# FFN up-projection: the running sum for one value quadrant is carried in PSUM bank 2 instead of SBUF, with the final scaled copy on the Scalar engine; two SBUF tensors change position

A Trainium2 kernel in raw Bass, reviewed for correctness before it was run.

## The reference

~~~python
import jax, jax.numpy as jnp
from jax import lax
import numpy as np
D_MODEL = 2048
BATCH = 1
SEQ = 256
DEPTH = 1
HEAD_DIM = 128
N_HEADS_FOX = 8
N_HEADS_DIL = 8
DIL_PATTERNS = ((128, 1), (512, 4), (2048, 16))
Q_BLOCK = 128
D_FF = 5632
CONV_WIDTH = 3
EPS = 1e-6
NEG_INF = -1e30
W_FOX = N_HEADS_FOX * HEAD_DIM
W_DIL = N_HEADS_DIL * HEAD_DIM
IN_SPLITS = (W_FOX, W_FOX, W_FOX, N_HEADS_FOX, W_DIL, W_DIL, W_DIL, D_MODEL, D_MODEL)
IN_COLS = sum(IN_SPLITS)
kernel_name = "hybrid_fox_dilated_convffn"
def rms_norm(x, g):
    xf = x.astype(jnp.float32)
    y = xf * lax.rsqrt(jnp.mean(xf * xf, axis=-1, keepdims=True) + EPS)
    return (y * g.astype(jnp.float32)).astype(x.dtype)
def alibi_slopes(n_heads):
    return jnp.asarray(2.0 ** (-8.0 * np.arange(1, n_heads + 1) / n_heads), dtype=jnp.float32)
def split_heads(a, n_heads):
    b, s, _ = a.shape
    return a.reshape(b, s, n_heads, HEAD_DIM).transpose(0, 2, 1, 3)
def merge_heads(a):
    b, h, s, d = a.shape
    return a.transpose(0, 2, 1, 3).reshape(b, s, h * d)
def fox_attention(q, k, v, log_f):
    b, h, s, d = q.shape
    nb = s // Q_BLOCK
    scale = 1.0 / np.sqrt(d)
    c = jnp.cumsum(log_f, axis=-1)
    qb = q.reshape(b, h, nb, Q_BLOCK, d).transpose(2, 0, 1, 3, 4)
    cb = c.reshape(b, h, nb, Q_BLOCK).transpose(2, 0, 1, 3)
    kpos = jnp.arange(s)
    def block(args):
        n, qn, cn = args
        sc = jnp.einsum('bhqd,bhkd->bhqk', qn, k) * scale
        sc = sc + cn[..., :, None] - c[:, :, None, :]
        qpos = n * Q_BLOCK + jnp.arange(Q_BLOCK)
        sc = jnp.where(kpos[None, :] <= qpos[:, None], sc, NEG_INF)
        p = jax.nn.softmax(sc, axis=-1)
        return jnp.einsum('bhqk,bhkd->bhqd', p, v)
    o = lax.map(block, (jnp.arange(nb), qb, cb))
    return o.transpose(1, 2, 0, 3, 4).reshape(b, h, s, d)
def dilated_pattern(q, k, v, slopes, window, dil):
    b, h, s, d = q.shape
    steps = window // dil
    L = s // dil
    nb = -(-L // steps)
    Lp = nb * steps
    scale = 1.0 / np.sqrt(d)
    def to_sub(a):
        return a.reshape(b, h, L, dil, d).transpose(0, 1, 3, 2, 4)
    qs = jnp.pad(to_sub(q), ((0, 0), (0, 0), (0, 0), (0, Lp - L), (0, 0)))
    qb = qs.reshape(b, h, dil, nb, steps, d)
    def band(a):
        ap = jnp.pad(to_sub(a), ((0, 0), (0, 0), (0, 0), (steps, Lp - L), (0, 0)))
        prev = ap[:, :, :, :Lp].reshape(b, h, dil, nb, steps, d)
        cur = ap[:, :, :, steps:].reshape(b, h, dil, nb, steps, d)
        return jnp.concatenate([prev, cur], axis=4)
    kb, vb = band(k), band(v)
    sc = jnp.einsum('bhrnqd,bhrnkd->bhrnqk', qb, kb) * scale
    i = jnp.arange(steps)[:, None]
    j = jnp.arange(2 * steps)[None, :]
    dist = i + steps - j
    ksub = jnp.arange(nb)[:, None, None] * steps + j[None] - steps
    valid = (dist >= 0) & (dist <= steps) & (ksub >= 0)
    penalty = slopes[None, :, None, None, None, None] * (dil * dist).astype(jnp.float32)
    sc = jnp.where(valid, sc - penalty, NEG_INF)
    m = jnp.max(sc, axis=-1, keepdims=True)
    e = jnp.exp(sc - m)
    den = jnp.sum(e, axis=-1)
    o = jnp.einsum('bhrnqk,bhrnkd->bhrnqd', e, vb) / den[..., None]
    lse = m[..., 0] + jnp.log(den)
    def from_sub(a, tail):
        a = a.reshape((b, h, dil, Lp) + tail)[:, :, :, :L]
        perm = (0, 1, 3, 2) + tuple(range(4, 4 + len(tail)))
        return a.transpose(perm).reshape((b, h, s) + tail)
    return from_sub(o, (d,)), from_sub(lse, ())
def dilated_attention(q, k, v, slopes):
    outs, lses = [], []
    for window, dil in DIL_PATTERNS:
        o, l = dilated_pattern(q, k, v, slopes, window, dil)
        outs.append(o)
        lses.append(l)
    o = jnp.stack(outs, axis=0)
    w = jax.nn.softmax(jnp.stack(lses, axis=0), axis=0)
    return jnp.sum(w[..., None] * o, axis=0)
def qk_norm(a, g):
    af = a.astype(jnp.float32)
    af = af * lax.rsqrt(jnp.mean(af * af, axis=-1, keepdims=True) + EPS)
    return af * g.astype(jnp.float32)[None, :, None, :]
def setup_inputs(seed: int = 0) -> dict:
    key = jax.random.key(seed)
    ks = jax.random.split(key, 20)
    f32 = jnp.float32
    def nrm(k, shape, scale):
        return jax.random.normal(k, shape, f32) * scale
    return {
        "x": jax.random.normal(ks[0], (BATCH, SEQ, D_MODEL), f32),
        "g_attn": 1.0 + nrm(ks[1], (DEPTH, D_MODEL), 0.02),
        "w_in": nrm(ks[2], (DEPTH, D_MODEL, IN_COLS), D_MODEL ** -0.5),
        "b_forget": 3.0 + nrm(ks[3], (DEPTH, N_HEADS_FOX), 0.5),
        "g_q_fox": 1.0 + nrm(ks[4], (DEPTH, N_HEADS_FOX, HEAD_DIM), 0.02),
        "g_k_fox": 1.0 + nrm(ks[5], (DEPTH, N_HEADS_FOX, HEAD_DIM), 0.02),
        "g_q_dil": 1.0 + nrm(ks[6], (DEPTH, N_HEADS_DIL, HEAD_DIM), 0.02),
        "g_k_dil": 1.0 + nrm(ks[7], (DEPTH, N_HEADS_DIL, HEAD_DIM), 0.02),
        "w_br_fox": nrm(ks[8], (DEPTH, W_FOX, D_MODEL), W_FOX ** -0.5),
        "w_br_dil": nrm(ks[9], (DEPTH, W_DIL, D_MODEL), W_DIL ** -0.5),
        "w_out": nrm(ks[10], (DEPTH, D_MODEL, D_MODEL), D_MODEL ** -0.5),
        "g_ffn": 1.0 + nrm(ks[11], (DEPTH, D_MODEL), 0.02),
        "w_up": nrm(ks[12], (DEPTH, D_MODEL, 2 * D_FF), D_MODEL ** -0.5),
        "w_conv": nrm(ks[13], (DEPTH, CONV_WIDTH, 2 * D_FF), CONV_WIDTH ** -0.5),
        "b_conv": nrm(ks[14], (DEPTH, 2 * D_FF), 0.02),
        "w_down": nrm(ks[15], (DEPTH, D_FF, D_MODEL), D_FF ** -0.5),
    }
def reference(x, g_attn, w_in, b_forget, g_q_fox, g_k_fox, g_q_dil, g_k_dil,
              w_br_fox, w_br_dil, w_out, g_ffn, w_up, w_conv, b_conv, w_down):
    b, s, _ = x.shape
    offs = np.cumsum(IN_SPLITS)[:-1].tolist()
    slopes = alibi_slopes(N_HEADS_DIL)
    for l in range(DEPTH):
        h = rms_norm(x, g_attn[l])
        proj = h @ w_in[l]
        qa, ka, va, fa, qb, kb, vb, ga, gb = jnp.split(proj, offs, axis=-1)
        q_a = qk_norm(split_heads(qa, N_HEADS_FOX), g_q_fox[l])
        k_a = qk_norm(split_heads(ka, N_HEADS_FOX), g_k_fox[l])
        v_a = split_heads(va, N_HEADS_FOX).astype(jnp.float32)
        log_f = jax.nn.log_sigmoid((fa + b_forget[l]).astype(jnp.float32)).transpose(0, 2, 1)
        o_a = merge_heads(fox_attention(q_a, k_a, v_a, log_f)).astype(x.dtype)
        q_b = qk_norm(split_heads(qb, N_HEADS_DIL), g_q_dil[l])
        k_b = qk_norm(split_heads(kb, N_HEADS_DIL), g_k_dil[l])
        v_b = split_heads(vb, N_HEADS_DIL).astype(jnp.float32)
        o_b = merge_heads(dilated_attention(q_b, k_b, v_b, slopes)).astype(x.dtype)
        merged = jax.nn.sigmoid(ga) * (o_a @ w_br_fox[l]) + jax.nn.sigmoid(gb) * (o_b @ w_br_dil[l])
        x = x + merged @ w_out[l]
        h = rms_norm(x, g_ffn[l])
        u = h @ w_up[l]
        up = jnp.pad(u, ((0, 0), (CONV_WIDTH - 1, 0), (0, 0)))
        wc = w_conv[l]
        conv = sum(wc[t] * up[:, t:t + s] for t in range(CONV_WIDTH)) + b_conv[l]
        gate, val = jnp.split(conv, 2, axis=-1)
        x = x + (jax.nn.silu(gate) * val) @ w_down[l]
    return x
_drawn_inputs = setup_inputs
def setup_inputs(seed=0):
    import zlib
    import numpy as np
    out = dict(_drawn_inputs(seed))
    spreads = {}
    factors = {'g_attn': 6.108,
     'g_q_fox': 8.0,
     'g_k_fox': 8.0,
     'g_q_dil': 8.0,
     'g_k_dil': 8.0,
     'g_ffn': 3.962,
     'b_conv': 3.969}
    for name, (base, spread) in spreads.items():
        noise = np.random.default_rng([zlib.crc32(name.encode()), seed]).standard_normal(out[name].shape)
        drawn = base * np.exp(spread * noise) if base else spread * noise
        out[name] = __import__('jax').numpy.asarray(drawn.astype(out[name].dtype))
    for name, factor in factors.items():
        out[name] = (out[name] * factor).astype(out[name].dtype)
    return out
~~~

## The kernel before

This version passed the check below.

Parts that the change does not touch are left out, as marked.

~~~python
import numpy as np
from contextlib import ExitStack
import concourse.bass as bass
from concourse import mybir
P = 128
SEQ = 256
RT = SEQ // P
DM = 2048
HD = 128
NHEADS = 16
D_FF = 5632
NB = 512
KU = 2
UNIT = KU * NB
UPR = 8
KT = DM // P
RAW_SLOTS = 4
EPS = 1e-6
NEG = -1e30
GROUPS = 4
X_SLOTS = (5, 7)
WARM_UP = 9
BLOCKS = D_FF // NB
CT = NB // P
RING = 6
QU = 2
HK = KU * QU
GATE_UNIT = 24
PAIRS = 7
QK = 3
PLAIN = UPR - 2 * QU
LATE = 4
STEPS = ("P3", "P1", "P7", "P6", "P5", "P2", "P4")
QX = QU + 1
FULL = 2
def quarters(i):
    return QX if i >= FULL else QU
def plain_units(i):
    return UPR - 2 * quarters(i)
def first_pair(q):
# ... lines 41 to 56 left out
GATES = gate_units()
GATE_LOADS = [unit for unit in GATES if unit[0] != "H"]
GATE_LOAD_AT = {unit: k for k, unit in enumerate(GATE_LOADS)}
GATE_AT = {unit: GATE_UNIT + n for n, unit in enumerate(GATES)}
BR_UNIT = GATE_UNIT + len(GATES)
OUT_UNIT = BR_UNIT + 4 * UPR
FF_UNIT = OUT_UNIT + 3 * UPR
GATE_PARTS = ("P3", "P5", "P6")
# ... lines 65 to 80 left out
SCORES_AT = {("H", "P1", 1): 0, ("G", 0, 3): 1, ("G", 1, 3): 2, ("V", 3): 3}
TURN_AT = {("G", 0, 2): 0, ("H", "P4", 1): 1, ("V", 2): 2, ("V", 6): 3}
VALUES_AT = {("G", 0, 3): 0, ("G", 1, 3): 1, ("V", 3): 2, ("V", 7): 3}
ROWS_AT = {("V", 3): (0, 0), ("V", 4): (0, 1), ("V", 6): (1, 0), ("V", 7): (1, 1)}
# ... lines 85 to 88 left out
HEAD_UNITS = [(0, 0), (1, 0), (0, 1), (1, 1)] + [(R, u) for R in range(3) for u in range(UPR) if u > 1 or R == 2]
HEAD_AT = {unit: n for n, unit in enumerate(HEAD_UNITS)}
ROUND_BANKS = ((2, 3), (0, 1), (2, 3))
OUT_BANKS = ((6, 7), (1, 3), (0, 2))
def ffn_units():
    units = []
    for i in range(BLOCKS):
# ... lines 96 to 108 left out
        if i == 0:
            units += product("P3") + out(0) + product("P1") + out(1) + product("P7") + out(2)
            units += product("P6") + out(3, 4, 5, 6, 7) + product("P5")
            units += plain(1, 0, 1, 2, 3) + product("P2") + product("P4")
            units += plain(0, 0, 1) + product("P3", 1) + plain(0, 2, 3)
            continue
        if i < FULL:
            units += product("P1") + product("P7") + product("P6") + product("P5")
            units += plain(1, 0, 1, 2, 3) + down(0) + product("P2") + down(1) + product("P4")
            units += plain(0, 0) + down(2) + plain(0, 1, 2) + down(3) + plain(0, 3)
            continue
        units += product("P3") + down(4) + product("P1") + some("P7", 0, 1) + down(5) + some("P7", 2)
        units += product("P6") + down(6) + product("P5") + down(7) + plain(1, 0, 1) + down(0) + down(1)
        units += some("P2", 0, 1) + some("P4", 0, 1) + some("P2", 2) + some("P4", 2)
        units += plain(0, 0) + down(2) + plain(0, 1) + down(3)
    units += [("D", BLOCKS - 2, u) for u in range(LATE - 1, UPR)]
    units += [("D", BLOCKS - 1, u) for u in range(UPR)]
    return units
FFN = ffn_units()
AT = {unit: FF_UNIT + m for m, unit in enumerate(FFN)}
UNITS = FF_UNIT + len(FFN)
LOADS = [unit for unit in FFN if unit[0] != "S"]
LOAD_AT = {unit: m for m, unit in enumerate(LOADS)}
WIDE_AT = 18
FIRST_SLOTS = (8, 9, 0, 1, 2, 3)
MORE_SLOTS = (6, 5)
NARROW_AT = WIDE_AT + 8
SLOTS = 10
SHIFTED = (12, 13, 14, 15)
def slot_of(k):
    if k < WIDE_AT:
        return FIRST_SLOTS[k % 6]
    m = (k - WIDE_AT) % 8
    return (MORE_SLOTS + FIRST_SLOTS)[m] if k < NARROW_AT or m else 4
def next_in_slot(k):
    return next((m for m in range(k + 1, len(LOADS)) if slot_of(m) == slot_of(k)), len(LOADS))
# ... lines 145 to 147 left out
def sums_before(i):
    return QU * PAIRS + sum(quarters(b) for b in range(i))
X_PLAIN = WIDE_AT + MORE_SLOTS.index(6)
PART_AT = {name: n + 1 for n, name in enumerate(STEPS)}
FA_COL = 3 * 1024
DIL_COL = FA_COL + 8
GATE_COL = DIL_COL + 3 * 1024
S_ID = 0
S_GATT = S_ID + P
S_GFFN = S_GATT + KT
S_GQK = S_GFFN + KT
S_MHALF = S_GQK + 32
S_SEL = S_MHALF + 8
S_WC = S_SEL + 8
S_BC = S_WC + 3 * 88
S_BF = S_BC + 88
S_SLOPE = S_BF + 8
S_N = S_SLOPE + 8
WF_PAD = P - 16
C_U = 0
C_M = C_U + P
C_MASK = C_M + P
C_ND = C_MASK + 3 * P
C_CNT = C_ND + 3 * P
C_N = C_CNT + 3 * P
def decoder_layer(nc, x, x_t, smalls, consts, w_in, w_fox, w_dil, w_out, w_up, w_down, decay_dram, out):
    f32 = mybir.dt.float32
    f32r = mybir.dt.float32r
    ALU = mybir.AluOpType
    ACT = mybir.ActivationFunctionType
    AX = mybir.AxisListType
    def rows_of(w):
        return w.rearrange("(k p) n -> p k n", p=P)
    x_rows = x.rearrange("b (r p) n -> p (b r) n", p=P)
    out_rows = out.rearrange("b (r p) n -> p (b r) n", p=P)
    w_in_v, w_fox_v, w_dil_v = rows_of(w_in), rows_of(w_fox), rows_of(w_dil)
    w_out_v = rows_of(w_out)
    ctx = ExitStack()
    with ctx:
        def sb(name, shape, dt=f32):
            return ctx.enter_context(nc.sbuf_tensor(name, shape, dt))
        def sem(name):
            return ctx.enter_context(nc.semaphore(name))
        consts_sb = sb("consts_sb", [P, C_N])
        st = sb("st", [P, 96])
        raw = sb("raw", [P, RAW_SLOTS, UNIT])
        raw_x = sb("raw_x", [P, QU, UNIT])
        raw_y = sb("raw_y", [P, QU, UNIT])
        w_hi = sb("w_hi", [P, RING, KU, NB], f32r)
        w_lo = sb("w_lo", [P, RING, KU, NB], f32r)
        act_a = sb("actA", [P, KT * 2 * SEQ], f32r)
        act_b = sb("actB", [P, KT * 2 * SEQ], f32r)
        actA = act_a[:, :].rearrange("p (k s) -> p k s", s=2 * SEQ)
        actB = act_b[:, :].rearrange("p (k s) -> p k s", s=2 * SEQ)
        parts_b = act_b[:, 0:4 * HK * 2 * P].rearrange("p (b k s) -> p b k s", b=4, s=2 * P)
        parts_a = act_a[:, 0:4 * HK * 2 * P].rearrange("p (b k s) -> p b k s", b=4, s=2 * P)
        own_parts = sb("own_parts", [P, 2 * HK * 2 * P], f32r)
        work = sb("work", [P, 8192])
        odd = sb("odd", [P, 3072])
        tmp = sb("tmp", [P, RT, NB])
        softmax = sb("softmax", [P, 9 * P])
        prob, prob_t, prep = softmax[:, 0:3 * P], softmax[:, 3 * P:6 * P], softmax[:, 6 * P:9 * P]
        smalls_sb = sb("smalls_sb", [P, S_N])
        wf = sb("wf", [P, 2 * SEQ], f32r)
        acc = ctx.enter_context(nc.psum_tensor("acc", [P, 8, 512], f32))
        bank = [acc[:, i, :] for i in range(8)]
        ident = smalls_sb[:, S_ID:S_ID + P]
        upper = consts_sb[:, C_U:C_U + P]
        upper_ones = consts_sb[:, C_U:C_U + 2 * P]
        mask = consts_sb[:, C_MASK:C_MASK + 3 * P]
        neg_dist = consts_sb[:, C_ND:C_ND + 3 * P]
        count = consts_sb[:, C_CNT:C_CNT + 3 * P]
        mhalf = smalls_sb[:, S_MHALF:S_MHALF + 8]
        xr = work[:, 4096:8192].rearrange("p (r n) -> p r n", r=RT)
        xt = work[:, 0:4096].rearrange("p (k s) -> p k s", k=KT)
        ga = work[:, 0:4096].rearrange("p (r n) -> p r n", r=RT)
        gb = work[:, 4096:8192].rearrange("p (r n) -> p r n", r=RT)
        wf_raw = odd[:, 0:128].rearrange("p (k n) -> p k n", k=KT)
        wf_k = wf[:, 0:16 * KT].rearrange("p (k c n) -> p k c n", k=KT, c=2)
        forget = odd[:, 128:128 + 3 * 16].rearrange("p (a n) -> p a n", a=3)
        fa_t = odd[0:16, 256:768]
        heads = (work, odd)
        def q_of(g):
            return heads[g % 2][:, 0:1024].rearrange("p (j s) -> p j s", j=4)
        def k_of(g):
            return heads[g % 2][:, 1024:2048].rearrange("p (j s) -> p j s", j=4)
        def v_of(g):
            return heads[g % 2][:, 2048:3072].rearrange("p (r n) -> p r n", r=RT)
        x2t = work[:, 0:4096].rearrange("p (k s) -> p k s", k=KT)
# ... lines 237 to 243 left out
        def gate_part(name, kt):
# ... lines 245 to 247 left out
            if name in ("P1", "P7"):
                part = own[:, ("P1", "P7").index(name), kt, :]
                return part[:, 0:P], part[:, P:2 * P]
            at, r = {"P2": (HK + kt, 0), "P4": (HK + kt, 1)}[name]
            return actA[:, at, r * P:r * P + P], actA[:, at, SEQ + r * P:SEQ + r * P + P]
        def gate_quarter(at, r, half):
# ... lines 254 to 285 left out
        a12, a22 = x2t[:, HK:2 * HK, 0:P], x2t[:, HK:2 * HK, P:SEQ]
        fp32_part = {"P1": a11, "P2": a12, "P4": a22, "P5": sum_at(0), "P6": sum_at(1), "P7": sum_at(2),
                     "P3": sum_at(3)}
        m11, m21 = x2t[:, 8:10, 0:P], x2t[:, 8:10, P:SEQ]
        m12, m22 = x2t[:, 10:12, 0:P], x2t[:, 10:12, P:SEQ]
        def more_sum(m):
            return odd[:, UNIT + m * KU * P:UNIT + (m + 1) * KU * P].rearrange("p (k s) -> p k s", k=KU)
        fp32_more = {"P1": m11, "P2": m12, "P4": m22, "P5": more_sum(0), "P6": more_sum(1), "P7": more_sum(2),
                     "P3": more_sum(3)}
        raw_at = [raw[:, s, :] for s in range(RAW_SLOTS)] + [
# ... lines 296 to 364 left out
        def _(sp):
# ... lines 366 to 489 left out
            for n, unit in enumerate(FFN, FF_UNIT):
# ... lines 491 to 510 left out
                elif name == "P2" and i + 1 < BLOCKS:
# ... lines 512 to 519 left out
                    if i == FULL - 1 and q == QU - 1:
                        sp.wait_ge(lo_done, AT[LOADS[X_PLAIN]])
                        load_b11(FULL, QU)
                elif name == "P4" and i + 1 < BLOCKS:
# ... lines 524 to 535 left out
        def _(pe):
# ... lines 537 to 551 left out
            def plain_unit(n, act, kts, o0, o1, u0_wait):
# ... lines 553 to 566 left out
                mm.then_inc(used, 1)
            def product_unit(n, name, q, o, first, last):
                pe.wait_ge(lo_done, n)
                s = n % RING
# ... lines 571 to 836 left out
            def turn_val(i):
                pe.wait_ge(c11_done, i + 1)
                pe.wait_ge(c21_done, i + 1)
                pe.wait_ge(conv_done, 2 * i + 1)
                turn_up(val, val_ready)
            def turn_gate(i):
                pe.wait_ge(c12_done, i + 1)
                pe.wait_ge(c22_done, i + 1)
                if i:
                    pe.wait_ge(conv_done, 2 * i)
                else:
                    pe.wait_ge(x2t_done, KT)
                turn_up(gate, gate_ready)
            def product(n, i, name, q):
                if q == 0:
                    if name == "P3" and i:
                        pe.wait_ge(c12_done, i)
                    elif name == "P3":
                        pe.wait_ge(x2_done, 2)
                    elif name == "P1" and i:
                        pe.wait_ge(u1_copied, i)
                    elif name == "P1":
                        pe.wait_ge(x2_done, 3)
                    elif name == "P7" and i:
                        pe.wait_ge(c21_done, i)
                    elif name == "P6":
                        pe.wait_ge(p1_copied, i + 1)
                    elif name == "P5":
                        pe.wait_ge(v_copied, i + 1)
                    elif name == "P2" and i:
                        pe.wait_ge(c11_done, i)
                    elif name == "P4":
                        pe.wait_ge(c22_done, i + 1)
                    if i == 0:
                        pe.wait_ge(part_lo, PART_AT[name])
                if i == FULL and q == QU:
                    pe.wait_ge(more_lo, PART_AT[name])
                o = bank[{"P3": 1, "P1": 0, "P7": 3, "P6": 0, "P5": 0, "P2": 2, "P4": 3}[name]][:, :]
                product_unit(n, name, q, o, q == 0 and name in ("P3", "P1", "P7", "P2"), q == quarters(i) - 1)
            def plain_up(n, i, side, j):
                if i == 0 and side == 1 and j % 2 == 0:
                    pe.wait_ge(plain_lo, j // 2 + 1)
                kt = KU * (2 * quarters(i) + j)
                o0, o1 = (bank[1], bank[0]) if side else (bank[2], bank[3])
                act = actA if kt < 3 * CT else actB
                plain_unit(n, act, (kt, kt + 1), o0[:, :], o1[:, :], i + 1 if side and j == 0 else 0)
            def down_pair(i, c):
                at = 4 * (i - BLOCKS + 2) + c
                pairs = {2: (0, 1), 3: (2, 3), 4: (5, 6), 5: (0, 1), 6: (2, 3), 7: (4, 7)}.get(at, (5, 6))
                return bank[pairs[0]], bank[pairs[1]]
            def down_unit(n, i, u):
                c = u // 2
                if u == 0:
                    pe.wait_ge(a_lo, i + 1)
                if u % 2 == 0:
                    if i == BLOCKS - 2 and c == 2:
                        pe.wait_ge(c12_done, BLOCKS)
                        pe.wait_ge(u1_copied, BLOCKS)
                    elif i == BLOCKS - 2 and c == 3:
                        pe.wait_ge(c21_done, BLOCKS)
                    elif i == BLOCKS - 1 and c < 3:
                        pe.wait_ge(d_added, 8 * i - 4 + 2 * c)
                    elif i == BLOCKS - 1:
                        pe.wait_ge(conv_done, 2 * BLOCKS)
                    elif i or c:
                        pe.wait_ge(d_added, 8 * i + 2 * c)
                last = i == BLOCKS - 1 and u == UPR - 1
# ... lines 904 to 931 left out
        def _(act):
            def high(n):
                if n >= UNITS:
                    return
                if GATE_UNIT <= n < BR_UNIT and GATES[n - GATE_UNIT][0] == "H":
                    _, c, name, q = GATES[n - GATE_UNIT]
                    src = raw_x[:, q, :] if name in ("P1", "P5", "P2") else raw_y[:, q, :]
                    if name == "P1":
                        act.wait_ge(x_loaded[q], 16 * (2 * c + 1))
                    elif name == "P5":
                        act.wait_ge(x_summed[q], 16 * (c + 1))
                    elif name == "P2":
                        act.wait_ge(x_loaded[q], 16 * (2 * c + 2))
                    elif name == "P3":
# ... lines 946 to 1020 left out
            def x2t_copy(c, banks):
                for b in range(2):
                    act.wait_ge(x2t_ready, 2 * c + b + 1)
                    for j in range(2):
                        kt = 4 * c + 2 * b + j
                        nc.scalar.activation(x2t[:, kt, :], banks[b][:, j * SEQ:(j + 1) * SEQ], ACT.Copy,
                                             scale=smalls_sb[:, S_GFFN + kt:S_GFFN + kt + 1]).then_inc(x2t_done, 1)
            def part_high(name):
                if name == "P1":
# ... lines 1030 to 1035 left out
                if at >= 0:
                    act.wait_ge(used, AT["O", 3, at] + 1)
                nc.scalar.activation(part_of(name)[:, :, 0:P], fp32_part[name], ACT.Copy,
                                     scale=-1.0 if name == "P1" else 1.0).then_inc(part_hi, 1)
            def plain_high(c):
                act.wait_ge(x2t_done, 4 * (c + 1))
                to = actB if c == 3 else actA
                if c == 2:
                    act.wait_ge(used, AT["O", 3, 5] + 1)
                nc.scalar.activation(to[:, 4 * c:4 * c + 4, 0:SEQ], x2t[:, 4 * c:4 * c + 4, :], ACT.Copy)\
                    .then_inc(plain_hi, 1)
            def more_high(name):
# ... lines 1048 to 1050 left out
                nc.scalar.activation(more_of(name)[:, :, 0:P], fp32_more[name], ACT.Copy,
                                     scale=-1.0 if name == "P1" else 1.0).then_inc(more_hi, 1)
            act.dma_start(smalls_sb[:, S_GATT:S_GFFN], smalls[:, S_GATT:S_GFFN]).then_inc(gains_in, 16)
            act.wait_ge(warm, 1)
            nc.scalar.activation(st[:, 90:91], st[:, 91:92], ACT.Square).then_inc(warm, 1)
            def scaled_high(u):
                act.wait_ge(xt_in[u], 16)
                for kt in (KU * u, KU * u + 1):
                    nc.scalar.activation(actA[:, kt, 0:SEQ], xt[:, kt, :], ACT.Copy,
                                         scale=smalls_sb[:, S_GATT + kt:S_GATT + kt + 1]).then_inc(h_hi, 1)
            for kt in range(KU):
                act.wait_ge((first_tile, w_loaded[0])[kt], 16)
# ... lines 1063 to 1067 left out
                nc.scalar.activation(actA[:, kt, 0:SEQ], xt[:, kt, :], ACT.Copy,
                                     scale=smalls_sb[:, S_GATT + kt:S_GATT + kt + 1]).then_inc(h_hi, 1)
            act.wait_ge(second_tile, 16)
            nc.scalar.activation(w_hi[:, 1, 0, :], raw[:, 1, 0:NB], ACT.Copy).then_inc(tile_high, 1)
# ... lines 1072 to 1099 left out
            for slot in range(3 * UPR):
# ... lines 1101 to 1105 left out
                if slot in (8, 15, 23):
                    R = (8, 15, 23).index(slot)
# ... lines 1108 to 1144 left out
                if slot == 10:
                    act.dma_start(consts_sb[:, :], consts).then_inc(consts_in, 16)
                if slot == 16:
                    act.wait_ge(fa_ready, 1)
# ... lines 1149 to 1159 left out
                if slot == 21:
                    act.wait_ge(decay_summed, 1)
                    nc.scalar.activation(decay, bank[5][0:8, 0:SEQ], ACT.Copy, scale=-1.0).then_inc(decay_out, 1)
                    act.wait_ge(decay_out, 1)
                    act.dma_start(decay_dram, decay).then_inc(decay_kept, 16)
            def gate_sum(n, unit):
                c = unit[1]
                if unit == ("H", c, "P1", QU - 1):
                    act.wait_ge(used, n + 1)
                    if 0 < c <= QK:
                        act.wait_ge(qkt_ready, 4 * (c + 1))
                    nc.scalar.activation(pair_sum(c, 0, 0), bank[0], ACT.Copy, scale=-1.0).then_inc(g_p1, 1)
                elif unit == ("H", c, "P6", QU - 1):
                    act.wait_ge(used, n + 1)
                    nc.scalar.activation(pair_sum(c, 0, 1), bank[0], ACT.Copy, scale=-1.0).then_inc(g_v, 1)
                elif unit == ("H", c, "P5", QU - 1):
                    act.wait_ge(used, n + 1)
# ... lines 1177 to 1187 left out
            def gate_sigmoid(c, r):
                act.wait_ge((g_c11, g_c21)[r], QK + c + 1)
                act.wait_ge((g_c12, g_c22)[r], QK + c + 1)
                both = work_rows[:, :, r, c * NB:(c + 1) * NB]
                nc.scalar.activation(both, both, ACT.Sigmoid, scale=xrs[:, r:r + 1]).then_inc(g_sig, 1)
            def squares(c, side):
                act.wait_ge((g_c11, g_c12)[side], c + 1)
# ... lines 1195 to 1199 left out
            for n, unit in enumerate(GATES, GATE_UNIT):
# ... lines 1201 to 1228 left out
                elif unit == ("G", QK, 1, 0):
                    act.wait_ge(warm, 2)
                    nc.scalar.activation(st[:, 91:92], st[:, 90:91], ACT.Sigmoid)
            for c in range(4):
                for u in range(4):
# ... lines 1234 to 1267 left out
            def newest_tap(i, side):
                act.wait_ge((gate_ready, val_ready)[side], i + 1)
                if side:
                    act.wait_ge(silu_done, i + 1)
# ... lines 1272 to 1274 left out
                for j in range(CT):
                    t = nc.scalar.activation(conv[:, j, :], bank[(4, 7)[j // 2]][:, (j % 2) * SEQ:(j % 2 + 1) * SEQ],
                                             ACT.Identity,
                                             scale=smalls_sb[:, S_WC + 2 * 88 + ct + j:S_WC + 2 * 88 + ct + j + 1],
                                             bias=smalls_sb[:, S_BC + ct + j:S_BC + ct + j + 1])
                t.then_inc(tap2, 1)
            def scaled(part, r):
                act.wait_ge(rs_x, 2)
                nc.scalar.activation(part, part, ACT.Copy, scale=xrs2[:, r:r + 1]).then_inc(up_scaled, 1)
            def gate_silu(i):
                act.wait_ge(conv_done, 2 * i + 1)
                if i:
                    act.wait_ge(a_lo, i)
                nc.scalar.activation(silu, conv, ACT.Silu).then_inc(silu_done, 1)
            def hidden_high(i):
                act.wait_ge(a_ready, i + 1)
                if i > 1:
                    act.wait_ge(used, AT["D", i - 2, UPR - 1] + 1)
                elif i:
                    act.wait_ge(used, AT["U", i, 0, plain_units(i) - 1] + 1)
                else:
                    act.wait_ge(used, AT["O", 3, UPR - 1] + 1)
                nc.scalar.activation(hidden_of(i)[:, :, 0:SEQ], silu, ACT.Copy).then_inc(a_hi, 1)
            def running_sum(n, unit):
                i = unit[1]
                if unit == ("S", i, "P1", quarters(i) - 1):
                    act.wait_ge(used, n + 1)
                    if i:
                        act.wait_ge(val_ready, i)
                        act.wait_ge(nrs_ready, 1)
                    nc.scalar.activation(val[0], bank[0][:, :], ACT.Copy, scale=nrs2[:, 0:1] if i else -1.0)\
                        .then_inc(p1_copied, 1)
                elif unit == ("S", i, "P6", quarters(i) - 1):
                    act.wait_ge(used, n + 1)
                    nc.scalar.activation(val[1], bank[0][:, :], ACT.Copy, scale=nrs2[:, 1:2] if i else -1.0)\
                        .then_inc(v_copied, 1)
                elif unit == ("S", i, "P5", quarters(i) - 1):
                    act.wait_ge(used, n + 1)
                    if i:
                        act.wait_ge(gate_ready, i)
                    else:
                        act.wait_ge(part_lo, len(STEPS) - 1)
                        act.wait_ge(x2_sq, RT * 3)
                    nc.scalar.activation(gate[0], bank[0][:, :], ACT.Copy, scale=xrs2[:, 0:1] if i else 1.0)\
                        .then_inc(u0_copied, 1)
                elif unit == ("U", i, 1, plain_units(i) - 1):
                    act.wait_ge(used, n + 1)
                    if i == 0:
                        act.wait_ge(rs_x, 2)
                    nc.scalar.activation(gate[1], bank[0][:, :], ACT.Copy, scale=xrs2[:, 1:2]).then_inc(u1_copied, 1)
            for n, unit in enumerate(FFN, FF_UNIT):
                running_sum(n, unit)
                if unit == ("S", 0, "P5", QU - 1):
                    x2t_copy(3, bank[4:6])
                    plain_high(3)
                elif unit == ("S", 1, "P1", QU - 1):
                    newest_tap(0, 1)
                elif unit == ("S", 1, "P5", QU - 1):
                    hidden_high(0)
                if unit == ("S", 1, "P6", 1):
                    high(n - 1 + RING)
                if unit != ("S", 1, "P6", 0):
                    high(n + RING)
                if unit == ("S", 0, "P5", QU - 1):
                    x2_squares(3)
                elif unit == ("U", 0, 1, 0):
                    act.wait_ge(warm, 2)
                    nc.scalar.activation(st[:, 91:92], st[:, 90:91], ACT.Silu)
                if unit[0] == "D":
                    if unit == ("D", BLOCKS - 2, LATE - 1):
# ... lines 1345 to 1347 left out
                    elif unit[2] == 6 and unit[1] < BLOCKS - 2:
                        hidden_high(unit[1] + 1)
                    elif unit[2] == 2 and FULL <= unit[1] + 1 < BLOCKS:
                        gate_silu(unit[1] + 1)
                    continue
                if unit[0] == "O":
                    u = unit[2]
                    if u == 2:
                        x2t_copy(2, bank[4:6])
                    elif u == 3:
                        part_high("P5")
                    elif u == 5:
                        part_high("P2")
                        plain_high(2)
                    elif u == 6:
                        part_high("P4")
                    continue
                if unit[0] == "U":
                    _, i, side, j = unit
                    if i == 0 and side == 1 and j == 1:
                        act.wait_ge(u0_copied, 1)
                        scaled(gate[0], 0)
                    elif i == 0 and side == 0 and j == 0:
                        act.wait_ge(v_copied, 1)
                        scaled(val[0], 0)
                        scaled(val[1], 1)
                    if side == 0 and j == (2 if i else 3):
                        gate_silu(i)
                    elif unit == ("U", 1, 1, 1):
                        for part in ("P3", "P1", "P7", "P6"):
                            more_high(part)
                    elif unit == ("U", 1, 1, 2):
                        for part in ("P5", "P2", "P4"):
                            more_high(part)
                    continue
                _, i, name, q = unit
                if name == "P1" and q == 1 and i >= FULL:
                    newest_tap(i - 1, 1)
                elif name == "P4" and q == (0 if i >= FULL else 1):
                    newest_tap(i, 0)
        @block.vector
        def _(dve):
            def low(n):
                if n >= UNITS:
                    return
                if GATE_UNIT <= n < BR_UNIT and GATES[n - GATE_UNIT][0] == "H":
                    _, c, name, q = GATES[n - GATE_UNIT]
                    src = raw_x[:, q, :] if name in ("P1", "P5", "P2") else raw_y[:, q, :]
                elif n < FF_UNIT:
                    src = raw[:, raw_use(n)[0], :]
                elif FFN[n - FF_UNIT][0] != "S":
                    src = raw_at[slot_of(LOAD_AT[FFN[n - FF_UNIT]])]
                else:
                    _, i, name, q = FFN[n - FF_UNIT]
                    src = (x_at if name in ("P1", "P5", "P2") else y_at)[q]
                dve.wait_ge(hi_done, n)
                nc.vector.tensor_tensor(w_lo[:, n % RING, :, :], src.rearrange("p (k n) -> p k n", k=KU),
                                        w_hi[:, n % RING, :, :].bitcast(f32), ALU.subtract).then_inc(lo_done, 1)
                if (GATE_UNIT <= n < BR_UNIT and GATES[n - GATE_UNIT][2] == "P2"
                        or n >= FF_UNIT and FFN[n - FF_UNIT][2] == "P2" and q == 0 and i >= FULL):
                    dve.wait_ge(lo_done, n)
                    nc.vector.tensor_tensor(y_at[q], y_at[q], x_at[q], ALU.add).then_inc(t4_added, 1)
                elif (n >= FF_UNIT and FFN[n - FF_UNIT][2] == "P7"
                      or GATE_UNIT <= n < BR_UNIT and GATES[n - GATE_UNIT][2] == "P7"):
                    dve.wait_ge(lo_done, n)
                    nc.vector.tensor_tensor(y_at[q], y_at[q], x_at[q], ALU.add).then_inc(t2_added, 1)
            def softmax_head(h, bias, dil):
# ... lines 1415 to 1419 left out
                for i, (a, b) in enumerate(parts):
                    if dil:
                        t = nc.vector.reduce_max(mx[:, i:i + 1], prob[:, a:b], AX.X)
                    else:
                        t = nc.vector.tensor_tensor_reduce(out=prob[:, a:b], in0=bank[4][:, a:b], in1=bias[:, a:b],
                                                           scale=1.0, scalar=-3.0e38, op0=ALU.add, op1=ALU.max,
                                                           accum_out=mx[:, i:i + 1])
                t.then_inc(row_max, 1)
# ... lines 1428 to 1430 left out
                if dil:
                    for i, (a, b) in enumerate(parts):
                        t = nc.vector.tensor_tensor_reduce(out=prob[:, a:b], in0=prob[:, a:b], in1=count[:, a:b],
                                                           scale=1.0, scalar=0.0, op0=ALU.mult, op1=ALU.add,
                                                           accum_out=den[:, i:i + 1])
                    t.then_inc(den_ready, 1)
# ... lines 1437 to 1534 left out
            def whole(m, at, r):
                nc.vector.tensor_tensor(h_of[m], gate_quarter(at, r, 0).bitcast(f32),
                                        gate_quarter(at, r, 1).bitcast(f32), ALU.add).then_inc(h_made, 1)
            def quarters(slot):
                x11, x21, x22, x12 = h_of
                if slot == 8:
# ... lines 1541 to 1769 left out
            def add_down(n, i, c):
# ... lines 1771 to 1775 left out
                for r in range(RT):
# ... lines 1777 to 1779 left out
                    nc.vector.tensor_tensor(part, down_banks(i, c)[r][:, :], part, ALU.add).then_inc(d_added, 1)
            def result(o, scale, part, done):
                nc.vector.scalar_tensor_tensor(out=part, in0=o, scalar=scale, in1=part, op0=ALU.mult, op1=ALU.add)\
                    .then_inc(done, 1)
            def empty_banks(n, unit):
                kind, i = unit[0], unit[1]
                if kind == "D" and unit[2] % 2 == 1:
                    add_down(n, i, unit[2] // 2)
                    if unit[2] == 1 and FULL <= i + 1 < BLOCKS:
                        dve.wait_ge(u1_copied, i + 2)
                        result(bank[3][:, :], nrs2[:, 1:2], gate[1], c22_done)
                elif unit == ("D", i, 0) and 0 < i + 1 < FULL:
                    dve.wait_ge(u1_copied, i + 2)
                    result(bank[3][:, :], nrs2[:, 1:2], gate[1], c22_done)
                elif unit == ("U", i, 1, plain_units(i) - 1):
                    dve.wait_ge(used, n + 1)
                    dve.wait_ge(u0_copied, i + 1)
                    dve.wait_ge(up_scaled, 1)
                    result(bank[1][:, :], xrs2[:, 0:1], gate[0], c12_done)
                    if i == 0:
                        dve.wait_ge(u1_copied, 1)
                        dve.wait_ge(nrs_ready, 1)
                        result(bank[3][:, :], nrs2[:, 1:2], gate[1], c22_done)
                elif unit == ("U", 0, 0, 2) or unit == ("U", i, 0, plain_units(i) - 1) and i:
                    dve.wait_ge(used, AT["U", i, 0, plain_units(i) - 1] + 1)
                    dve.wait_ge(v_copied, i + 1)
                    dve.wait_ge(up_scaled, 3)
                    result(bank[2][:, :], xrs2[:, 0:1], val[0], c11_done)
                    result(bank[3][:, :], xrs2[:, 1:2], val[1], c21_done)
                elif unit == ("O", 3, UPR - 1):
                    add_x2(n, 3, bank[6:8])
            for n, unit in enumerate(FFN, FF_UNIT):
                empty_banks(n, unit)
                if unit == ("S", 0, "P5", QU - 1):
                    plain_low(3)
                elif unit == ("S", 1, "P5", QU - 1):
                    hidden_low(0)
                low(n + RING)
                if unit[0] == "D":
                    _, i, u = unit
                    if i == BLOCKS - 2 and u == LATE - 1:
                        older_tap(BLOCKS - 1, 1, 1)
                        older_tap(BLOCKS - 1, 1, 0)
                        hidden(BLOCKS - 1)
                    elif i == BLOCKS - 2 and u == LATE:
                        hidden_low(BLOCKS - 1)
                    elif u == 6 and i < BLOCKS - 2:
                        hidden_low(i + 1)
                    continue
                if unit[0] == "O":
                    u = unit[2]
                    if u == 4:
                        part_low("P5")
                    elif u == 6:
                        part_low("P2")
                        plain_low(2)
                    continue
                if unit[0] == "U":
# ... lines 1838 to 1840 left out
                    elif side == 1 and j == 1 and i == 0:
                        dve.wait_ge(rs_x, 2)
                        nc.vector.tensor_scalar(nrs2, xrs2, -1.0, None, ALU.mult).then_inc(nrs_ready, 1)
                    elif side == 1 and j == 2 and i == 1:
                        for part in ("P3", "P1", "P7", "P6"):
                            more_low(part)
                    elif side == 1 and j == 3 and i == 1:
                        for part in ("P5", "P2", "P4"):
                            more_low(part)
                    elif side == 0 and j < 2 and i < FULL and (i or j == 0):
                        older_tap(i, 0, 1 - j)
                    continue
# ... lines 1853 to 1870 left out
        def _(pool):
# ... lines 1872 to 1891 left out
            nc.gpsimd.memset(actB[:, KT - 1, :].bitcast(f32), 0.0).then_inc(warm_data, 1)
            nc.gpsimd.memset(st[:, 91:92], 1.0).then_inc(warm, 1)
            nc.gpsimd.memset(wf[:, 16 * KT:].bitcast(f32), 0.0).then_inc(pad_done, 1)
            pool.wait_ge(ident_in, 32)
# ... lines 1896 to 1938 left out
            for n, unit in enumerate(FFN, FF_UNIT):
# ... lines 1940 to 1948 left out
                elif name == "P6" and (q or i < FULL):
                    pool.wait_ge(lo_done, n)
                    add_tile(0, i, second_pair(q), y_at[q], y_summed[q])
                    if i == 0 and q == QU - 1:
                        pool.wait_ge(ms_x, 2)
                        nc.gpsimd.tensor_tensor(xrs2, xms, mhalf[:, 0:2], ALU.pow).then_inc(rs_x, 1)
def _constants():
    c = np.zeros((P, C_N), np.float32)
# ... lines 1957 to 1966 left out
def kernel(x, g_attn, w_in, b_forget, g_q_fox, g_k_fox, g_q_dil, g_k_dil, w_br_fox, w_br_dil, w_out, g_ffn,
# ... lines 1968 to 1994 left out
    aps = [nc.dram_tensor(n, a.shape, f32, kind="ExternalInput").ap() for n, a in arrays.items()]
    aps.append(nc.dram_tensor("decay", (8, SEQ), f32, kind="Internal").ap())
    aps.append(nc.dram_tensor("out", (1, SEQ, DM), f32, kind="ExternalOutput").ap())
# ... lines 1998 to 2001 left out
~~~

## The change

The Strassen-style up-projection used to copy minus P1 into `val[0]` in SBUF, build P2 and the plain products in bank 2, and join the two with a Vector `result`. Now the Scalar engine writes minus P1 straight into bank 2, and P2 and the plain units accumulate onto it. A single Scalar copy scaled by `xrs2` then evacuates the finished quadrant into `val[0]`. This removes one Vector pass per block and one rescale in block 0; `consts_sb` and `st` also move behind the large tensors.

~~~diff
--- before.py
+++ after.py
@@ -187,10 +187,8 @@
         def sb(name, shape, dt=f32):
             return ctx.enter_context(nc.sbuf_tensor(name, shape, dt))
         def sem(name):
             return ctx.enter_context(nc.semaphore(name))
-        consts_sb = sb("consts_sb", [P, C_N])
-        st = sb("st", [P, 96])
         raw = sb("raw", [P, RAW_SLOTS, UNIT])
         raw_x = sb("raw_x", [P, QU, UNIT])
         raw_y = sb("raw_y", [P, QU, UNIT])
         w_hi = sb("w_hi", [P, RING, KU, NB], f32r)
@@ -207,9 +205,11 @@
         tmp = sb("tmp", [P, RT, NB])
         softmax = sb("softmax", [P, 9 * P])
         prob, prob_t, prep = softmax[:, 0:3 * P], softmax[:, 3 * P:6 * P], softmax[:, 6 * P:9 * P]
         smalls_sb = sb("smalls_sb", [P, S_N])
+        consts_sb = sb("consts_sb", [P, C_N])
         wf = sb("wf", [P, 2 * SEQ], f32r)
+        st = sb("st", [P, 96])
         acc = ctx.enter_context(nc.psum_tensor("acc", [P, 8, 512], f32))
         bank = [acc[:, i, :] for i in range(8)]
         ident = smalls_sb[:, S_ID:S_ID + P]
         upper = consts_sb[:, C_U:C_U + P]
@@ -862,18 +862,18 @@
                     elif name == "P6":
                         pe.wait_ge(p1_copied, i + 1)
                     elif name == "P5":
                         pe.wait_ge(v_copied, i + 1)
-                    elif name == "P2" and i:
-                        pe.wait_ge(c11_done, i)
+                    elif name == "P2":
+                        pe.wait_ge(p1_copied, i + 1)
                     elif name == "P4":
                         pe.wait_ge(c22_done, i + 1)
                     if i == 0:
                         pe.wait_ge(part_lo, PART_AT[name])
                 if i == FULL and q == QU:
                     pe.wait_ge(more_lo, PART_AT[name])
                 o = bank[{"P3": 1, "P1": 0, "P7": 3, "P6": 0, "P5": 0, "P2": 2, "P4": 3}[name]][:, :]
-                product_unit(n, name, q, o, q == 0 and name in ("P3", "P1", "P7", "P2"), q == quarters(i) - 1)
+                product_unit(n, name, q, o, q == 0 and name in ("P3", "P1", "P7"), q == quarters(i) - 1)
             def plain_up(n, i, side, j):
                 if i == 0 and side == 1 and j % 2 == 0:
                     pe.wait_ge(plain_lo, j // 2 + 1)
                 kt = KU * (2 * quarters(i) + j)
@@ -1298,13 +1298,9 @@
             def running_sum(n, unit):
                 i = unit[1]
                 if unit == ("S", i, "P1", quarters(i) - 1):
                     act.wait_ge(used, n + 1)
-                    if i:
-                        act.wait_ge(val_ready, i)
-                        act.wait_ge(nrs_ready, 1)
-                    nc.scalar.activation(val[0], bank[0][:, :], ACT.Copy, scale=nrs2[:, 0:1] if i else -1.0)\
-                        .then_inc(p1_copied, 1)
+                    nc.scalar.activation(bank[2][:, :], bank[0][:, :], ACT.Copy, scale=-1.0).then_inc(p1_copied, 1)
                 elif unit == ("S", i, "P6", quarters(i) - 1):
                     act.wait_ge(used, n + 1)
                     nc.scalar.activation(val[1], bank[0][:, :], ACT.Copy, scale=nrs2[:, 1:2] if i else -1.0)\
                         .then_inc(v_copied, 1)
@@ -1316,8 +1312,13 @@
                         act.wait_ge(part_lo, len(STEPS) - 1)
                         act.wait_ge(x2_sq, RT * 3)
                     nc.scalar.activation(gate[0], bank[0][:, :], ACT.Copy, scale=xrs2[:, 0:1] if i else 1.0)\
                         .then_inc(u0_copied, 1)
+                elif unit == ("U", 0, 0, 2) or unit == ("U", i, 0, plain_units(i) - 1) and i:
+                    act.wait_ge(used, AT["U", i, 0, plain_units(i) - 1] + 1)
+                    if i:
+                        act.wait_ge(val_ready, i)
+                    nc.scalar.activation(val[0], bank[2][:, :], ACT.Copy, scale=xrs2[:, 0:1]).then_inc(c11_done, 1)
                 elif unit == ("U", i, 1, plain_units(i) - 1):
                     act.wait_ge(used, n + 1)
                     if i == 0:
                         act.wait_ge(rs_x, 2)
@@ -1368,9 +1369,8 @@
                         act.wait_ge(u0_copied, 1)
                         scaled(gate[0], 0)
                     elif i == 0 and side == 0 and j == 0:
                         act.wait_ge(v_copied, 1)
-                        scaled(val[0], 0)
                         scaled(val[1], 1)
                     if side == 0 and j == (2 if i else 3):
                         gate_silu(i)
                     elif unit == ("U", 1, 1, 1):
@@ -1802,10 +1802,9 @@
                         result(bank[3][:, :], nrs2[:, 1:2], gate[1], c22_done)
                 elif unit == ("U", 0, 0, 2) or unit == ("U", i, 0, plain_units(i) - 1) and i:
                     dve.wait_ge(used, AT["U", i, 0, plain_units(i) - 1] + 1)
                     dve.wait_ge(v_copied, i + 1)
-                    dve.wait_ge(up_scaled, 3)
-                    result(bank[2][:, :], xrs2[:, 0:1], val[0], c11_done)
+                    dve.wait_ge(up_scaled, 2)
                     result(bank[3][:, :], xrs2[:, 1:2], val[1], c21_done)
                 elif unit == ("O", 3, UPR - 1):
                     add_x2(n, 3, bank[6:8])
             for n, unit in enumerate(FFN, FF_UNIT):
~~~

## The check

The check is the build for the chip, then a run in the instruction-level simulator with its race detector on. The run must end, and the outputs must be finite and agree with the reference within bounds. The ways it can end:

A. it passes
B. a data race: two accesses to the same memory (SBUF, PSUM or DRAM) that nothing orders, a PSUM bank conflict among them
C. a semaphore race: a wait that different increments can meet, or an increment or clear that is not ordered with a wait and can change what the wait sees
D. deadlock or hang: instructions wait on each other for ever, whether the build finds the cycle, the simulator stops, or the run times out
E. NaN or inf turns up in an output or on the way
F. wrong values: finite, but they differ from the reference by more than the check allows
G. a read of memory that was never written or still holds another tile's data, or an access out of bounds
H. the build refuses the kernel: no space, an operand or instruction that the hardware rules do not allow, or a check of the builder such as low-precision accumulation
I. the chip stops the program with an error

## The review, before the run

**Arithmetic.** Before, c11 was `xrs*bank2 + val[0]` with `val[0] = -xrs*bank0`. Now bank 2 starts at `-bank0`, P2 and the plain units add to it, and the copy scales by `xrs2[:, 0:1]`. The value is the same up to fp32 rounding. Block 0 no longer needs `scaled(val[0], 0)`.

**Accumulating onto a Scalar write.** P2 loses its first flag, so it adds only where bank 2's written bits are set. The Trainium skill's PSUM page says Scalar writes neither set nor clear these bits, and that a matmul without the flag adds where they are set.
- Block 0: the last matmul group in bank 2 is output column 2, `OUT_BANKS[2] = (0, 2)`, covering 128 partitions by 512 columns. All bits are set.
- Later blocks: up to the last evacuation, the PE writes bank 2 only in P2 and `plain_up` side 0, at full width. The visible transposes use banks 4, 5 and 7.
- The seed is therefore kept in every block.

**Bank 2 ordering.**
- Block 0: P1 waits `x2_done, 3`, which covers the Vector reads of banks 0 and 2. The seed waits `used, n + 1` of P1's last unit.
- The seed to P2: `pe.wait_ge(p1_copied, i + 1)`. P6 has the same wait before touching bank 0.
- Plain units to the evacuation: `used` at the last side-0 unit, plus 1. Block 0 evacuates at `("U", 0, 0, 2)` but waits for unit 3, one unit ahead. RING is 6, so its weights are already prepared and there is no cycle.
- Evacuation to the next P2: the next seed follows it in Scalar order, and P2 waits for that seed.

**Least trusted place.** The Scalar read of bank 2 in block i-1 and the Scalar seed of block i are on one engine. For i >= 2, `newest_tap(i - 1, 1)` at P1 q=1 waits `val_ready, i`. The PE gives that only after `c11_done, i`, so the pair is ordered before the q=2 seed. For i = 1 the seed runs just before `newest_tap(0, 1)`, and the old `val_ready` wait is gone. A semaphore chain exists only if `turn_val(0)` precedes the last P1 unit on the PE, in lines not shown. Otherwise the order is in-order issue on one queue, with two short PE units between.

**The tail.** `down_unit` for block `BLOCKS - 2`, c == 3, reuses banks 2 and 3 and waits only `c21_done`. That used to imply c11, since Vector did both. Now it needs `turn_val(BLOCKS - 1)`, which waits `c11_done`, to come earlier on the PE. The taps and `hidden(BLOCKS - 1)` sit at D unit 3 and `hidden_low` at unit 4, so that transpose very likely precedes unit 6.

**Removed waits.**
- `nrs_ready` before P6's scale in block 1: Vector waits `nrs_ready` before c22, P4 waits `c22_done, 1`, and Scalar then waits `used` of later units. Ordered.
- `val_ready` before overwriting `val[1]` at P6: `newest_tap` waits for it at P1, earlier in Scalar order.
- `val[0]` itself: the new copy waits `val_ready, i`.
- `xrs2`: Scalar waited `rs_x, 2` at the end of side 1, before side 0.

**Counts.** `up_scaled` now reaches 2 (`gate[0]`, `val[1]`). Vector waits 1 and then 2. `c11_done` gets one increment per block, now from Scalar only, and `turn_val` waits i + 1.

**Space and rules.** The SBUF total is unchanged, every size is a multiple of 32 bytes, and no shown slice crosses a tensor. A Scalar fp32 write to PSUM is legal. Seed and PE work touch different banks at any one time (P7 is in bank 3).

Everything visible closes. What remains is the hidden position of the two `turn_val` calls and how the simulator treats a seeded bank.

A 0.67, B 0.16, C 0.01, D 0.03, E 0.01, F 0.08, G 0.01, H 0.02, I 0.01
Forecast: A

## The result

The version failed with a data race.

~~~text
RaceCondition: Single-core race (core 0)
WRITE(acc) without proper synchronization with prior op READ(acc) which is Activation instruction #552, but this WRITE is only synchronized with Activation instructions through #551.
Prior Instruction I-9398 : ACT Activation wait:S[unit_used]>=290 out=[dt.float32@tmp_set:[[1024, 128], [1, 512]]] in=[dt.float32@acc_set+1024:[[4096, 128], [1, 512]], 0, dt.float32@st_set+88:[[96, 128], [1, 1]], 0] func=ActivationFunctionType.Copy  update:S[c11_done]++1
Current Instruction I-9411 : ACT Activation wait:S[unit_used]>=292 out=[dt.float32@acc_set+1024:[[4096, 128], [1, 512]]] in=[dt.float32@acc_set:[[4096, 128], [1, 512]], 0, -1, 0] func=ActivationFunctionType.Copy  update:S[p1_copied]++1
~~~

## The repair

A later version passed the same check. Against the failing version:

~~~diff
--- before.py
+++ after.py
@@ -1293,18 +1293,20 @@
                 elif i:
                     act.wait_ge(used, AT["U", i, 0, plain_units(i) - 1] + 1)
                 else:
                     act.wait_ge(used, AT["O", 3, UPR - 1] + 1)
                 nc.scalar.activation(hidden_of(i)[:, :, 0:SEQ], silu, ACT.Copy).then_inc(a_hi, 1)
             def running_sum(n, unit):
                 i = unit[1]
                 if unit == ("S", i, "P1", quarters(i) - 1):
                     act.wait_ge(used, n + 1)
+                    if i:
+                        act.wait_ge(c11_done, i)
                     nc.scalar.activation(bank[2][:, :], bank[0][:, :], ACT.Copy, scale=-1.0).then_inc(p1_copied, 1)
                 elif unit == ("S", i, "P6", quarters(i) - 1):
                     act.wait_ge(used, n + 1)
                     nc.scalar.activation(val[1], bank[0][:, :], ACT.Copy, scale=nrs2[:, 1:2] if i else -1.0)\
                         .then_inc(v_copied, 1)
                 elif unit == ("S", i, "P5", quarters(i) - 1):
                     act.wait_ge(used, n + 1)
                     if i:
                         act.wait_ge(gate_ready, i)
~~~

## Why

**Where it happens.** The prior instruction reads bank 2 (`acc_set+1024`) with scale `st_set+88`, waits `unit_used>=290` and raises `c11_done`. It is the new evacuation, `nc.scalar.activation(val[0], bank[2][:, :], ACT.Copy, scale=xrs2[:, 0:1])`.

The current instruction reads bank 0, writes bank 2 with scale -1, waits `unit_used>=292` and raises `p1_copied`. It is the new seed, `nc.scalar.activation(bank[2][:, :], bank[0][:, :], ACT.Copy, scale=-1.0)`.

The waits identify the trip. The evacuation waits for the last side-0 plain unit plus 1, so that unit is 289. The seed waits for the last P1 unit plus 1, so that is 291. Block 0's list ends in `plain(0, 2, 3)` and block 1's starts with `product("P1")`, two units at `QU = 2`. From `FULL` on, a block opens with P3 and down units, so the gap is larger. The pair is therefore block 0's evacuation and block 1's seed.

**Why nothing orders them.** The seed has one wait, `act.wait_ge(used, n + 1)`, which shows that the PE finished P1. It would also show that bank 2 had been read if the PE had waited, directly or through another engine, for `c11_done` 1 before that unit. `turn_val(0)` contains such a wait. The message says that the write is synchronized only through #551, while the read is #552, so that wait did not come before P1's last unit. What remains is Scalar queue order, which the detector does not accept for this pair.

**How the change opened it.** Before, bank 2's first writer in a block was P2, guarded by `pe.wait_ge(c11_done, i)`. The change made the seed the first writer and put `pe.wait_ge(p1_copied, i + 1)` in place of that wait, without giving `c11_done` to the seed. It also removed `act.wait_ge(val_ready, i)` from the same branch. The PE raises `val_ready` in `turn_val`, behind `c11_done`, so that wait would have carried the order as well.

Later blocks are covered. At P1 q=1, `newest_tap(i - 1, 1)` waits for `val_ready, i`, and the seed comes at q=2. In block 1 the seed runs at the top of the trip, before `newest_tap(0, 1)`.

**The repair.** `if i: act.wait_ge(c11_done, i)` is the whole repair. `c11_done` rises once per block, from the evacuation alone, so reaching `i` means that block i-1's read has completed. This is a real ordering edge on the exact hazard and does not merely silence the report. It cannot deadlock: the instruction that raises it is earlier in the same queue and waits on nothing later. P2 inherits the order through `p1_copied`. By the code, the wait is needed at i = 1 and redundant from i = 2.

Restoring the `val_ready` wait should also order the pair (not run).

**Unrelated.** The repair leaves alone the moves of `consts_sb` and `st`, the drop of P2's first flag, the `up_scaled` count, the removed `nrs_ready` wait and the tail's `c21_done` wait, and the repaired version passes. `st` appears in the message only as the scale operand.

**Not settled.** The PE lines that place `turn_val(0)` are left out, so its position is inferred from the message. What carried the order as far as #551 cannot be traced.

## On a chip

Harm is unlikely, though nothing shown settles it. The Trainium skill's PSUM page makes the Scalar queue strict FIFO, and by the code at least `gate_silu(0)` and the wait for two more PE units lie between the read and the write. The Vector page measures stale results only for same-engine reads after writes; no page measures a Scalar write overtaking an earlier Scalar read.

## The review in hindsight

The review found the exact pair under "Least trusted place", named i = 1, and noted that the old `val_ready` wait was gone. It then forecast A, with 0.16 on B.

The step that went wrong is "Otherwise the order is in-order issue on one queue, with two short PE units between." Whether the race detector would count queue order as order was not checked. The close, "Everything visible closes", passes over that question, though its next sentence still lists the position of the `turn_val` calls as open.

The shown code suggests the answer. `newest_tap` waits `act.wait_ge(silu_done, i + 1)` before rewriting `conv`, which `gate_silu` read on the same Scalar engine: the same hazard, guarded by a semaphore. Vector likewise waits `dve.wait_ge(lo_done, n)` on its own increment before the in-place add to `y_at[q]`.

The position of `turn_val(0)` was also hinted at. It needs `c21_done` 1, which Vector raises only after block 0's last unit has finished, so placing it before block 1's P1 units would stall the PE. The deleted `val_ready` wait, which followed `used, n + 1`, would have been redundant had `turn_val(0)` come first.

The accumulation on a seeded bank and the tail, where it also placed doubt, and the counts were not touched by the repair that passed.

## What to carry to other kernels

When a change gives a buffer a new first writer, check that the new one has the waits that guarded the old first writer, here `c11_done` for the seed, and that the old one now waits for the new one, here P2 through `p1_copied`. Queue order alone was reported here for a Scalar read and a later Scalar write of the same bank, so look for a semaphore on such same-engine pairs too. Before deleting a wait, list every hazard it covered, including ones on other buffers, and check the first trips separately, because a wait that covers later trips can come too late in an early one.
